# A change to a kernel

A Trainium2 kernel in Tile. Each change is traced through the code before it is run; then its result is given, and at the end why.

## The inputs

From the reference program:

~~~python
D_MODEL = 2048
BATCH = 1
SEQ = 256
DEPTH = 1
NORM_EPS = 1e-5
DILATED_CONFIGS = ((128, 1), (512, 4), (2048, 16))
N_ATTN_GROUPS = 3
ATTN_HEADS_PER_GROUP = 8
ATTN_HEAD_DIM = 128
ATTN_WIDTH = N_ATTN_GROUPS * ATTN_HEADS_PER_GROUP * ATTN_HEAD_DIM
ATTN_OUT_WIDTH = ATTN_HEADS_PER_GROUP * ATTN_HEAD_DIM
ATTN_BLOCK = 128
ROPE_DIMS = ATTN_HEAD_DIM // 4
ROPE_THETA = 500000.0
SSD_INNER = 2 * D_MODEL
SSD_HEAD_DIM = 64
SSD_HEADS = SSD_INNER // SSD_HEAD_DIM
SSD_GROUPS = 8
SSD_HEADS_PER_GROUP = SSD_HEADS // SSD_GROUPS
SSD_STATE = 128
SSD_CONV = 4
SSD_CHUNK = 128
SSD_CONV_CH = SSD_INNER + 2 * SSD_GROUPS * SSD_STATE
N_BRANCHES = 2
SPLIT_SIZES = (ATTN_WIDTH, ATTN_WIDTH, ATTN_WIDTH, ATTN_OUT_WIDTH, SSD_INNER, SSD_CONV_CH, SSD_HEADS, N_BRANCHES * D_MODEL)
D_IN_PROJ = sum(SPLIT_SIZES)
kernel_name = "hybrid_dilated_attn_ssd_gated_block"
_drawn_inputs = setup_inputs
def setup_inputs(seed: int = 0) -> dict:
    key = jax.random.key(seed)
    ks = jax.random.split(key, 16)
    f32 = jnp.float32
    x = jax.random.normal(ks[0], (BATCH, SEQ, D_MODEL), f32)
    positions = (jnp.arange(SEQ, dtype=jnp.int32)[None, :]
                 + jax.random.randint(ks[1], (BATCH, 1), 0, 4096, dtype=jnp.int32))
    norm_w = 1.0 + 0.02 * jax.random.normal(ks[2], (DEPTH, D_MODEL), f32)
    w_in = jax.random.normal(ks[3], (DEPTH, D_MODEL, D_IN_PROJ), f32) * D_MODEL ** -0.5
    conv_w = jax.random.normal(ks[4], (DEPTH, SSD_CONV, SSD_CONV_CH), f32) * SSD_CONV ** -0.5
    conv_b = 0.02 * jax.random.normal(ks[5], (DEPTH, SSD_CONV_CH), f32)
    dt0 = jnp.exp(jax.random.uniform(ks[6], (DEPTH, SSD_HEADS), f32, math.log(1e-3), math.log(1e-1)))
    dt_bias = dt0 + jnp.log(-jnp.expm1(-dt0))
    a_log = jnp.log(jax.random.uniform(ks[7], (DEPTH, SSD_HEADS), f32, 1.0, 16.0))
    d_skip = 1.0 + 0.02 * jax.random.normal(ks[8], (DEPTH, SSD_HEADS), f32)
    ssd_norm_w = 1.0 + 0.02 * jax.random.normal(ks[9], (DEPTH, SSD_INNER), f32)
    w_attn_br = jax.random.normal(ks[10], (DEPTH, ATTN_OUT_WIDTH, D_MODEL), f32) * ATTN_OUT_WIDTH ** -0.5
    w_ssd_br = jax.random.normal(ks[11], (DEPTH, SSD_INNER, D_MODEL), f32) * SSD_INNER ** -0.5
    gate_b = 0.02 * jax.random.normal(ks[12], (DEPTH, N_BRANCHES, D_MODEL), f32)
    w_out = jax.random.normal(ks[13], (DEPTH, D_MODEL, D_MODEL), f32) * D_MODEL ** -0.5
    final_norm_w = 1.0 + 0.02 * jax.random.normal(ks[14], (D_MODEL,), f32)
    return {"x": x, "positions": positions, "norm_w": norm_w, "w_in": w_in, "conv_w": conv_w,
            "conv_b": conv_b, "dt_bias": dt_bias, "a_log": a_log, "d_skip": d_skip,
            "ssd_norm_w": ssd_norm_w, "w_attn_br": w_attn_br, "w_ssd_br": w_ssd_br,
            "gate_b": gate_b, "w_out": w_out, "final_norm_w": final_norm_w}
def setup_inputs(seed=0):
    import zlib
    import numpy as np
    out = dict(_drawn_inputs(seed))
    spreads = {}
    factors = {'norm_w': 3.643,
     'conv_b': 15.256,
     'd_skip': 64.0,
     'ssd_norm_w': 28.891,
     'gate_b': 8.0,
     'final_norm_w': 7.75}
    for name, (base, spread) in spreads.items():
        noise = np.random.default_rng([zlib.crc32(name.encode()), seed]).standard_normal(out[name].shape)
        drawn = base * np.exp(spread * noise) if base else spread * noise
        out[name] = jnp.asarray(drawn.astype(out[name].dtype))
    for name, factor in factors.items():
        out[name] = (out[name] * factor).astype(out[name].dtype)
    return out
~~~

## The kernel

This version passes the check below.

~~~python
import math
from contextlib import ExitStack
import numpy as np
import concourse.bacc as bacc
import concourse.bass as bass
import concourse.tile as tile
from concourse import mybir
from concourse.bass_utils import run_bass_kernel_spmd
from concourse.masks import make_identity
from concourse._compat import with_exitstack
F32 = mybir.dt.float32
FR = mybir.dt.float32r
BF = mybir.dt.bfloat16
I32 = mybir.dt.int32
AF = mybir.ActivationFunctionType
OP = mybir.AluOpType
PSUM = bass.MemoryType.PSUM
P = 128
S = 256
DM = 2048
KT = DM // P
HEADS = 8
NG = 3
HD = 128
GROUPS = 8
GH = 8
SSD_HEADS = GROUPS * GH
ROT = 32
CONV = 4
EPS = 1e-5
SCALE = HD ** -0.5
NEG = -1e30
C1 = 6.28125
C2 = 1.93500518798828125e-3
C3 = 3.0133989639580249786376953125e-07
C4 = 2.0 * math.pi - C1 - C2 - C3
ROUND = 12582912.0
PI_LOW = 3.1415925
HALF = 2048.0
WARM = 14
@with_exitstack
def block_kernel(ctx: ExitStack, tc: tile.TileContext, a: dict, out: bass.AP):
    nc = tc.nc
    act, dve, pe, sp, pool = nc.scalar, nc.vector, nc.tensor, nc.sync, nc.gpsimd
    consts = ctx.enter_context(tc.tile_pool(name="consts", bufs=1))
    big = ctx.enter_context(tc.tile_pool(name="big", bufs=1))
    wts = ctx.enter_context(tc.tile_pool(name="wts", bufs=2))
    work = ctx.enter_context(tc.tile_pool(name="work", bufs=1))
    psum = ctx.enter_context(tc.tile_pool(name="psum", bufs=1, space=PSUM))
    cs_dram = nc.dram_tensor("cs_rows", (SSD_HEADS, S), F32, kind="Internal").ap()
    def ps(name, cols, bufs):
        return psum.tile([P, cols], F32, name=name, bufs=bufs)
    def ps_main():
        return ps("mm", 512, 4)
    def ps_tp():
        return ps("tp", 512, 2)
    def ps_o():
        return ps("po", 512, 1)
    def ps_sc():
        return ps("sc", 512, 1)
    def w_tile(name, cols, bufs):
        return work.tile([P, cols], F32, name=name, bufs=bufs)
    def g1():
        return w_tile("g1", 256, 5)
    def s1():
        return w_tile("s1", 256, 3)
    def small(name, eng=pool):
        t = consts.tile(list(a[name].shape), F32, name=name + "_sb")
        eng.dma_start(t, a[name])
        return t
    def every_row(dst, name, eng=pool):
        src = a[name]
        eng.dma_start(dst, bass.AP(tensor=src.tensor, offset=src.offset, ap=[[0, dst.shape[0]], [1, src.shape[1]]]))
    pending = []
    def step(n=2):
        for _ in range(n):
            if pending:
                try:
                    next(pending[0])
                except StopIteration:
                    pending.pop(0)
    def flush():
        while pending:
            step()
    def weights(src):
        cols = src.free_size()
        with tc.high_priority(offset=100000):
            raw = wts.tile([P, 1024], F32, name="raw", bufs=4)
            hi = wts.tile([P, 1024], FR, name="hi", bufs=4)
            lo = wts.tile([P, 1024], FR, name="lo", bufs=4)
            sp.dma_start(raw[:, :cols], src)
            act.copy(hi[:, :cols], raw[:, :cols])
            dve.tensor_sub(lo[:, :cols], raw[:, :cols], hi[:, :cols].bitcast(F32))
        return hi, lo
    def project(src, rhs, n=KT):
        step()
        pt = ps_main()
        for k in range(n):
            if k % 8 == 0:
                hi, lo = weights(src[:, k:k + 8].rearrange("p k c -> p (k c)"))
            w = slice(k % 8 * P, (k % 8 + 1) * P)
            pe.matmul(pt, hi[:, w], rhs[:, k].rearrange("p a t -> p (a t)"), start=k == 0, stop=False)
            pe.matmul(pt[:, :S], lo[:, w], rhs[:, k, 0], start=False, stop=k == n - 1)
        return pt
    def evac(dst, pt, scale=1.0, bias=None):
        tmp = g1()
        if bias is not None:
            act.activation(tmp, pt[:, S:], AF.Identity, bias=bias)
            dve.tensor_add(dst, pt[:, :S], tmp)
        elif scale != 1.0:
            act.mul(tmp, pt[:, S:], scale)
            dve.scalar_tensor_tensor(dst, pt[:, :S], scale, tmp, op0=OP.mult, op1=OP.add)
        else:
            act.copy(tmp, pt[:, S:])
            dve.tensor_add(dst, pt[:, :S], tmp)
    def silu_half(dst, half):
        th = g1()
        act.activation(th, half, AF.Tanh)
        dve.scalar_tensor_tensor(dst, th, 1.0, half, op0=OP.add, op1=OP.mult)
    def split(dst, src):
        act.copy(dst[:, 0], src)
        dve.tensor_sub(dst[:, 1], src, dst[:, 0].bitcast(F32))
    with tc.high_priority(offset=100000):
        nw = small("norm_w", sp)
    ones = consts.tile([P, P], F32, name="ones")
    dve.memset(ones, 1.0)
    ident = consts.tile([P, P], F32, name="ident")
    make_identity(nc, ident)
    warm = ps_main()
    for _ in range(WARM):
        pe.matmul(warm[:, :P], ones, ones, start=True, stop=True)
    xs = big.tile([P, KT, 2, S], FR, name="xs")
    xw = big.tile([P, KT, S], F32, name="xw", tag="ysum")
    xsq = big.tile([P, KT, S], F32, name="xsq", tag="oT")
    xu = big.tile([P, KT, 2, S], FR, name="xu", tag="ym")
    def load_x(i):
        k = slice(2 * i, 2 * i + 2)
        with tc.high_priority(offset=100000):
            sp.dma_start(xw[:, k], a["xT"][:, k])
        act.activation(xsq[:, k], xw[:, k], AF.Square)
        if i:
            pool.tensor_add(xsq[:, 0:2], xsq[:, 0:2], xsq[:, k])
        with tc.high_priority(offset=100000):
            for kk in range(2 * i, 2 * i + 2):
                dve.tensor_scalar(xw[:, kk], xw[:, kk], nw[:, kk:kk + 1], None, op0=OP.mult)
            act.copy(xu[:, k, 0], xw[:, k])
            dve.tensor_sub(xu[:, k, 1], xw[:, k], xu[:, k, 0].bitcast(F32))
    def rsqrt_mean(dst, total, n, tmp, tmp2):
        dve.tensor_scalar(tmp, total, 1.0 / n, EPS, op0=OP.mult, op1=OP.add)
        act.activation(tmp2, tmp, AF.Sqrt)
        dve.reciprocal(dst, tmp2)
        dve.tensor_mul(tmp2, dst, dst)
        dve.tensor_mul(tmp2, tmp2, tmp)
        dve.tensor_scalar(tmp2, tmp2, -0.5, 1.5, op0=OP.mult, op1=OP.add)
        dve.tensor_mul(dst, dst, tmp2)
    H = SSD_HEADS
    NV = NG * HD
    def apart(v):
        return v.rearrange("p (a h) -> p h a", h=2)
    def value_product(src, rhs, n, before=None):
        pv = [ps_main(), ps_main()]
        for kc in range(8):
            if before is not None:
                before(kc)
            hi, lo = weights(src[kc])
            for k in range(2):
                kk = kc * 2 + k
                w = slice(k * n, (k + 1) * n)
                x_hi, x_lo = apart(rhs[:, kk, 0]), apart(rhs[:, kk, 1])
                for t in range(2):
                    pe.matmul(pv[t][:, :n], x_hi[:, t], hi[:, w], start=kk == 0, stop=False)
                    pe.matmul(pv[t][:, :n], x_hi[:, t], lo[:, w], start=False, stop=False)
                    pe.matmul(pv[t][:, :n], x_lo[:, t], hi[:, w], start=False, stop=kk == KT - 1)
        return pv
    def values(pv, scale=1.0):
        v = w_tile("v", 2 * NV, 1).rearrange("p (t c) -> p t c", t=2)
        for t in range(2):
            act.mul(v[:, t], pv[t][:, :NV], scale if isinstance(scale, float) else scale[t])
        return v
    tok = consts.tile([P, 5, H], F32, name="tok")
    dt_b = consts.tile([P, H], F32, name="dt_b")
    every_row(dt_b, "dt_bias")
    a_neg = small("a_log")
    pv0 = value_product(a["w_v0"], xu, NV + H, before=load_x)
    pool.tensor_add(xsq[:, 0], xsq[:, 0], xsq[:, 1])
    tot = ps_o()
    for t in range(2):
        pe.matmul(tot[:, t:t + 1], apart(xsq[:, 0])[:, t], ones[:, :1], start=True, stop=True)
    rcol = work.tile([P, 6], F32, name="rcol")
    rsqrt_mean(rcol[:, 0:2], tot[:, 0:2], DM, rcol[:, 2:4], rcol[:, 4:6])
    rstd_ps = ps_tp()
    for t in range(2):
        pe.matmul(rstd_ps[:, t * P:(t + 1) * P], rcol[:, t:t + 1].to_broadcast([P, P]), ident, start=True, stop=True)
    rstd = w_tile("prev", 512, 1)[:, :S]
    act.copy(apart(rstd), rstd_ps[:, :S].rearrange("p (h a) -> p h a", h=2))
    def normalize():
        for i in range(4):
            k = slice(4 * i, 4 * i + 4)
            dve.tensor_mul(xw[:, k], xw[:, k], rstd[:, None, :].to_broadcast([P, 4, S]))
            act.copy(xs[:, k, 0], xw[:, k])
            dve.tensor_sub(xs[:, k, 1], xw[:, k], xs[:, k, 0].bitcast(F32))
            yield
    v0 = values(pv0, [rcol[:, 0:1], rcol[:, 1:2]])
    xv = w_tile("cb", S + P, 1)[:, :2 * H]
    for t in range(2):
        dve.scalar_tensor_tensor(xv[:, t * H:(t + 1) * H], pv0[t][:, NV:NV + H], rcol[:, t:t + 1], dt_b,
                                 op0=OP.mult, op1=OP.add)
    oT = big.tile([P, HEADS, 2, S], FR, name="oT", tag="oT")
    def step_sizes():
        scratch = w_tile("eight", GH * S, 1)
        e, r, s2, pol = (scratch[:, i * P:(i + 1) * P] for i in range(4))
        dve.scalar_tensor_tensor(e, xv, -1.0, xv, op0=OP.mult, op1=OP.max)
        act.activation(e, e, AF.Exp, scale=-1.0)
        dve.tensor_scalar(r, e, 2.0, None, op0=OP.add)
        dve.reciprocal(r, r)
        dve.tensor_mul(r, r, e)
        dve.tensor_mul(s2, r, r)
        dve.tensor_scalar(pol, s2, 2.0 / 15.0, None, op0=OP.mult)
        yield
        for n in (13, 11, 9, 7, 5, 3):
            dve.scalar_tensor_tensor(pol, pol, 2.0 / n, s2, op0=OP.add, op1=OP.mult)
        dve.scalar_tensor_tensor(pol, pol, 2.0, r, op0=OP.add, op1=OP.mult)
        dve.scalar_tensor_tensor(e, xv, 0.0, pol, op0=OP.max, op1=OP.add)
        act.activation(a_neg, a_neg, AF.Exp)
        dve.tensor_scalar(a_neg, a_neg, -1.0, None, op0=OP.mult)
        yield
        dp = ps_tp()
        for t in range(2):
            pe.transpose(dp[:H, t * P:(t + 1) * P], e[:, t * H:(t + 1) * H], ident)
        dt, cs, da, ex = (scratch[:H, 768 + i * S:768 + (i + 1) * S] for i in range(4))
        act.copy(apart(dt), dp[:H, :S].rearrange("p (h a) -> p h a", h=2))
        yield
        dve.tensor_scalar(da, dt, a_neg, None, op0=OP.mult)
        for c in range(2):
            ch = slice(c * P, (c + 1) * P)
            dve.tensor_tensor_scan(cs[:, ch], ones[:H], da[:, ch], 0.0, op0=OP.mult, op1=OP.add)
        pool.dma_start(cs_dram, cs)
        dve.tensor_scalar(ex[:, :P], cs[:, :P], -1.0, cs[:, P - 1:P], op0=OP.mult, op1=OP.add)
        yield
        t = ps_tp()
        for i, src in enumerate((dt[:, :P], dt[:, P:], cs[:, :P], cs[:, P:], ex[:, :P])):
            pe.transpose(t[:, i * H:(i + 1) * H], src, ident[:H, :H])
        act.copy(tok, t[:, :5 * H].rearrange("p (i h) -> p i h", h=H))
        yield
    def room(name):
        return consts.tile(list(a[name].shape), F32, name=name + "_sb")
    freq, sign, tri, conv_w, conv_b, d_col, ssd_nw, gate_b = late = [
        room(n) for n in ("inv_freq", "sign", "tri", "conv_w", "conv_b", "d_col", "ssd_norm_w", "gate_b")]
    mask = consts.tile([P, 2 * 512], BF, name="mask")
    def after_start(t):
        pool.tensor_copy(t, rcol[:, 0:1])
    def constants():
        mask_f = w_tile("cme", GH * P, 1)
        for t in (conv_w[:, 0, 0:1], conv_b[:, 0:1], mask_f[:, 0:1]):
            after_start(t)
        for t, n in zip(late, ("inv_freq", "sign", "tri", "conv_w", "conv_b", "d_col", "ssd_norm_w", "gate_b")):
            pool.dma_start(t, a[n])
        pool.dma_start(mask_f, a["mask"])
        yield
        act.mul(conv_w, conv_w, 0.5)
        act.mul(conv_b, conv_b, 0.5)
        act.copy(mask, mask_f)
        yield
    cosb = consts.tile([ROT, S], F32, name="cosb")
    sinb = consts.tile([ROT, S], F32, name="sinb")
    def angles():
        pi = work.tile([ROT, S], I32, name="pos_i", tag="za")
        every_row(pi, "pos")
        ang, n, nh = (s1()[:ROT] for _ in range(3))
        dve.tensor_copy(ang, pi)
        dve.tensor_scalar(ang, ang, freq, None, op0=OP.mult)
        dve.tensor_scalar(n, ang, 1.0 / (2.0 * math.pi), ROUND, op0=OP.mult, op1=OP.add)
        dve.tensor_scalar(n, n, ROUND, None, op0=OP.subtract)
        dve.tensor_scalar(nh, n, 1.0 / HALF, ROUND, op0=OP.mult, op1=OP.add)
        dve.tensor_scalar(nh, nh, ROUND, HALF, op0=OP.subtract, op1=OP.mult)
        dve.tensor_sub(n, n, nh)
        yield
        for c in (C1, C2, C3, C4):
            dve.scalar_tensor_tensor(ang, nh, -c, ang, op0=OP.mult, op1=OP.add)
            dve.scalar_tensor_tensor(ang, n, -c, ang, op0=OP.mult, op1=OP.add)
        dve.tensor_scalar(ang, ang, PI_LOW, -PI_LOW, op0=OP.min, op1=OP.max)
        act.activation(sinb, ang, AF.Sin)
        act.activation(cosb, ang, AF.Sin, scale=0.5)
        dve.tensor_scalar(sinb, sinb, sign, None, op0=OP.mult)
        dve.tensor_mul(cosb, cosb, cosb)
        dve.tensor_scalar(cosb, cosb, -2.0, 1.0, op0=OP.mult, op1=OP.add)
        yield
    sq_sum = consts.tile([P, S], F32, name="sq_sum")
    def ssd_stream(g):
        xbc = w_tile("six", 6 * S, 2).rearrange("p (i t) -> p i t", t=S)
        for i in range(6):
            ct = g * 4 + i if i < 4 else 32 + (i - 4) * GROUPS + g
            pt = project(a["w_xbc"][ct], xs)
            xc = work.tile([P, S + CONV - 1], F32, name="xc", bufs=2)
            dve.memset(xc[:, :CONV - 1], 0.0)
            evac(xc[:, CONV - 1:], pt)
            acc = g1()
            act.activation(acc, xc[:, CONV - 1:], AF.Identity, bias=conv_b[:, ct:ct + 1],
                           scale=conv_w[:, ct, CONV - 1:CONV])
            for j in range(CONV - 1):
                dve.scalar_tensor_tensor(acc, xc[:, j:j + S], conv_w[:, ct, j:j + 1], acc,
                                         op0=OP.mult, op1=OP.add)
            silu_half(xbc[:, i], acc)
        flush()
        zs = w_tile("four", 4 * S, 1).rearrange("p (i t) -> p i t", t=S)
        for i in range(4):
            pt = project(a["w_z"][8 + g * 4 + i], xs)
            zh = g1()
            evac(zh, pt, scale=0.5)
            silu_half(zs[:, i], zh)
        return xbc, zs
    def ssd_side(g, xbc, zs):
        hs = slice(g * GH, (g + 1) * GH)
        b, c = xbc[:, 4], xbc[:, 5]
        csb = w_tile("eight", GH * S, 1).rearrange("p (j t) -> p j t", t=S)
        pool.dma_start(csb, bass.AP(tensor=cs_dram.tensor, offset=cs_dram.offset + g * GH * S,
                                    ap=[[0, P], [S, GH], [1, S]]))
        cb_ps = ps_o()
        pe.matmul(cb_ps[:, :S], b[:, :P], c, start=True, stop=True)
        pe.matmul(cb_ps[:, S:S + P], b[:, P:], c[:, P:], start=True, stop=True)
        cb = w_tile("cb", S + P, 1)
        dve.tensor_mul(cb[:, :P], cb_ps[:, :P], tri)
        dve.tensor_mul(cb[:, S:], cb_ps[:, S:S + P], tri)
        act.copy(cb[:, P:S], cb_ps[:, P:S])
        yield
        xdt = w_tile("xdt", 2 * 512, 1).rearrange("p (c f) -> p c f", c=2)
        heads = lambda v: v.rearrange("p (j e) -> p j e", e=64)
        for ch in range(2):
            t = ps_tp()
            for i in range(4):
                pe.transpose(t[:, i * P:(i + 1) * P], xbc[:, i, ch * P:(ch + 1) * P], ident)
            dve.tensor_mul(heads(xdt[:, ch]), heads(t), tok[:, ch, hs, None].to_broadcast([P, GH, 64]))
            yield
        m1 = w_tile("cme", GH * P, 1).rearrange("p (j l) -> p j l", l=P)
        for dst, src, col, lo in ((m1, csb[:, :, P:], 3, S), (csb[:, :, :P], csb[:, :, :P], 2, 0),
                                  (csb[:, :, P:], csb[:, :, P:], 4, P)):
            for j in range(GH):
                bias = tok[:, col, g * GH + j:g * GH + j + 1]
                if col == 4:
                    act.activation(dst[:, j], src[:, j], AF.Exp, bias=bias)
                else:
                    act.activation(dst[:, j], src[:, j], AF.Relu, bias=bias, scale=-1.0)
            if col != 4:
                act.activation(dst, dst, AF.Exp, scale=-1.0)
            dve.tensor_mul(dst, dst, cb[:, None, lo:lo + P].to_broadcast([P, GH, P]))
            yield
        for i in range(4):
            y = ps_o() if i % 2 else ps_sc()
            for h in range(2):
                j = 2 * i + h
                e = slice(j * 64, (j + 1) * 64)
                rows = slice(h * 64, (h + 1) * 64)
                pe.matmul(y[rows, :S], xdt[:, 0, e], csb[:, j], start=True, stop=False)
                pe.matmul(y[rows, P:S], xdt[:, 1, e], m1[:, j], start=False, stop=True)
            ct = g * 4 + i
            yz = s1()
            dve.scalar_tensor_tensor(yz, xbc[:, i], d_col[:, ct:ct + 1], y[:, :S], op0=OP.mult, op1=OP.add)
            dve.tensor_mul(yz, yz, zs[:, i])
            if ct == 0:
                act.activation(sq_sum, yz, AF.Square)
            else:
                q = s1()
                act.activation(q, yz, AF.Square)
                dve.tensor_add(sq_sum, sq_sum, q)
            dst = ym[:, ct % KT]
            act.mul(dst[:, 0], yz, ssd_nw[:, ct:ct + 1])
            dve.scalar_tensor_tensor(dst[:, 1], yz, ssd_nw[:, ct:ct + 1], dst[:, 0].bitcast(F32),
                                     op0=OP.mult, op1=OP.subtract)
            yield
    swap = [(i + ROT // 2) % ROT for i in range(ROT)]
    def head_stream(h):
        src = xs if h else xu
        qk = w_tile("six", 6 * S, 2).rearrange("p (i t) -> p i t", t=S)
        for g in range(NG):
            for i, base in ((g, 0), (NG + g, NG * HEADS)):
                pt = project(a["w_qk"][base + g * HEADS + h], src)
                dst = qk[:, i].rearrange("p (h a) -> p h a", h=2)
                tmp = g1()
                act.copy(tmp, pt[:, S:])
                if h:
                    dve.tensor_add(dst, apart(pt[:, :S]), apart(tmp))
                else:
                    dve.tensor_add(tmp, pt[:, :S], tmp)
                    dve.tensor_mul(dst, apart(tmp), apart(rstd))
        flush()
        zh = g1()
        evac(zh, project(a["w_z"][h], src), scale=0.5)
        if h == 0:
            dve.tensor_mul(zh, zh, rstd)
        za = w_tile("za", S, 1)
        silu_half(za, zh)
        v = v0 if h == 0 else values(value_product(a["w_v"][h - 1], xs, NV))
        return qk, za, v
    def head_side(h, qk, za, v):
        both = w_tile("eight", GH * S, 1)
        sw = both[:ROT, :6 * S].rearrange("p (i t) -> p i t", t=S)
        rot = qk[:ROT]
        dve.stream_shuffle(sw, rot, swap)
        dve.tensor_mul(sw, sw, sinb[:, None, :].to_broadcast([ROT, 6, S]))
        dve.tensor_mul(rot, rot, cosb[:, None, :].to_broadcast([ROT, 6, S]))
        dve.tensor_add(rot, rot, sw)
        yield
        probs = w_tile("cme", 2 * 512, 1)
        pT = w_tile("xdt", 2 * 512, 1)
        o = ps_o()
        for t in range(2):
            tk = slice(t * P, (t + 1) * P)
            sc = ps_sc()
            pe.matmul(sc[:, :S], qk[:, 0, tk], qk[:, NG], start=True, stop=True)
            for g in (1, 2):
                pe.matmul(sc[:, (g + 1) * P:(g + 2) * P], qk[:, g, tk], qk[:, NG + g, tk], start=True, stop=True)
            p = probs[:, t * 512:(t + 1) * 512]
            st = work.tile([P, 4], F32, name="st", bufs=2)
            dve.tensor_tensor_reduce(p, sc, mask[:, t * 512:(t + 1) * 512], -SCALE, 3e38, op0=OP.add, op1=OP.min,
                                     accum_out=st[:, 0:1])
            act.activation(p, p, AF.Exp, bias=st[:, 0:1], scale=-1.0, accum_out=st[:, 1:2])
            dve.reciprocal(st[:, 2:3], st[:, 1:2])
            dve.tensor_scalar(p, p, st[:, 2:3], None, op0=OP.mult)
            yield
            tp = ps_tp()
            for i in range(4):
                pe.transpose(tp[:, i * P:(i + 1) * P], p[:, i * P:(i + 1) * P], ident)
            pt = pT[:, t * 512:(t + 1) * 512]
            act.copy(pt, tp)
            yield
        for t in range(2):
            for i, (kt, g) in enumerate(((0, 0), (1, 0), (t, 1), (t, 2))):
                pe.matmul(o[:, t * P:(t + 1) * P], v[:, kt, g * HD:(g + 1) * HD],
                          pT[:, t * 512 + i * P:t * 512 + (i + 1) * P], start=i == 0, stop=i == 3)
        oz = s1()
        dve.tensor_mul(apart(oz), o[:, :S].rearrange("p (h a) -> p h a", h=2), apart(za))
        split(oT[:, h], oz)
        yield
    def ssd_project(half):
        for m in range(KT):
            pt = project(a["w_ssd"][half, m], ym)
            tmp = g1()
            act.copy(tmp, pt[:, S:])
            if half:
                dve.tensor_add(ysum[:, m], ysum[:, m], tmp)
                dve.tensor_add(ysum[:, m], ysum[:, m], pt[:, :S])
            else:
                dve.tensor_add(ysum[:, m], pt[:, :S], tmp)
    def run_ssd(g):
        pending.append(ssd_side(g, *ssd_stream(g)))
    def run_head(h):
        pending.append(head_side(h, *head_stream(h)))
    pending += [normalize(), constants(), step_sizes(), angles()]
    run_head(0)
    ysum = big.tile([P, KT, S], F32, name="ysum", tag="ysum")
    ym = big.tile([P, KT, 2, S], FR, name="ym", tag="ym")
    for g in range(4):
        run_ssd(g)
    for h in range(1, 4):
        run_head(h)
    ssd_project(0)
    flush()
    for g in range(4, 8):
        run_ssd(g)
    for h in range(4, 8):
        run_head(h)
    flush()
    rs = consts.tile([P, S], F32, name="rs")
    tot2 = ps_o()
    pe.matmul(tot2[:, :S], ones, sq_sum, start=True, stop=True)
    rsqrt_mean(rs, tot2[:, :S], 2 * DM, g1(), g1())
    ssd_project(1)
    for m in range(KT):
        th = []
        for br in range(2):
            i = br * KT + m
            lg = g1()
            evac(lg, project(a["w_gate"][i], xs), bias=gate_b[:, i:i + 1])
            act.activation(lg, lg, AF.Tanh, scale=0.5)
            th.append(lg)
        ya = g1()
        evac(ya, project(a["w_attn"][m], oT, HEADS))
        dve.scalar_tensor_tensor(ya, th[0], 1.0, ya, op0=OP.add, op1=OP.mult)
        ys = ysum[:, m]
        dve.tensor_mul(ys, ys, rs)
        dve.scalar_tensor_tensor(ys, th[1], 1.0, ys, op0=OP.add, op1=OP.mult)
        dve.tensor_add(ya, ya, ys)
        act.mul(ym[:, m, 0], ya, 0.5)
        dve.scalar_tensor_tensor(ym[:, m, 1], ya, 0.5, ym[:, m, 0].bitcast(F32), op0=OP.mult, op1=OP.subtract)
    fw = w_tile("eight", DM, 1)
    every_row(fw, "final_norm_w")
    hres = big.tile([P, 2, DM], F32, name="hres", tag="ysum")
    ss = consts.tile([P, 2, 10], F32, name="ss")
    NB = 5
    edges = [0, 512, 1024, 1536, 1792, 2048]
    def out_block(nb, t, pt, xres):
        cols = slice(edges[nb], edges[nb + 1])
        n = cols.stop - cols.start
        dve.tensor_add(hres[:, t, cols], pt[:, :n], xres[:, t, :n])
        sqt = w_tile("prev", 512, 1)
        act.activation(sqt[:, :n], hres[:, t, cols], AF.Square, accum_out=ss[:, t, nb:nb + 1])
        dve.tensor_mul(hres[:, t, cols], hres[:, t, cols], fw[:, cols])
    def out_norm(t):
        rsqrt_mean(ss[:, t, 6:7], ss[:, t, 5:6], DM, ss[:, t, 7:8], ss[:, t, 8:9])
        for i in range(4):
            cols = slice(i * 512, (i + 1) * 512)
            if i % 2:
                act.mul(hres[:, t, cols], hres[:, t, cols], ss[:, t, 6:7])
            else:
                dve.tensor_scalar(hres[:, t, cols], hres[:, t, cols], ss[:, t, 6:7], None, op0=OP.mult)
            sp.dma_start(out[t * P:(t + 1) * P, cols], hres[:, t, cols])
    def residual(nb):
        n = edges[nb + 1] - edges[nb]
        xres = w_tile("cme", 4 * S, 1).rearrange("p (t c) -> p t c", t=2)
        pool.dma_start(xres[:, :, :n], a["x"].rearrange("(t p) d -> p t d", p=P)[:, :, edges[nb]:edges[nb + 1]])
        return xres
    for nb in range(NB - 1):
        n = edges[nb + 1] - edges[nb]
        xres = residual(nb)
        po = [ps_main(), ps_main()]
        per = 1024 // n
        for kk in range(KT):
            if kk % per == 0:
                hi, lo = weights(a[f"w_out{nb}"][kk // per])
            w = slice(kk % per * n, (kk % per + 1) * n)
            for t in range(2):
                tk = slice(t * P, (t + 1) * P)
                pe.matmul(po[t][:, :n], ym[:, kk, 0, tk], hi[:, w], start=kk == 0, stop=False)
                pe.matmul(po[t][:, :n], ym[:, kk, 0, tk], lo[:, w], start=False, stop=False)
                pe.matmul(po[t][:, :n], ym[:, kk, 1, tk], hi[:, w], start=False, stop=kk == KT - 1)
        for t in range(2):
            out_block(nb, t, po[t], xres)
    nb = NB - 1
    n = edges[nb + 1] - edges[nb]
    xres = residual(nb)
    wl = big.tile([P, 2, KT, n], FR, name="wl", tag="xs")
    for i in range(4):
        raw = wts.tile([P, 1024], F32, name="raw", bufs=4)
        sp.dma_start(raw, a[f"w_out{nb}"][i])
        k = slice(4 * i, 4 * i + 4)
        r3 = raw.rearrange("p (k c) -> p k c", k=4)
        act.copy(wl[:, 0, k], r3)
        dve.tensor_sub(wl[:, 1, k], r3, wl[:, 0, k].bitcast(F32))
    for t in range(2):
        tk = slice(t * P, (t + 1) * P)
        pt = ps_main()
        for kk in range(KT):
            pe.matmul(pt[:, :n], ym[:, kk, 0, tk], wl[:, 0, kk], start=kk == 0, stop=False)
            pe.matmul(pt[:, :n], ym[:, kk, 0, tk], wl[:, 1, kk], start=False, stop=False)
            pe.matmul(pt[:, :n], ym[:, kk, 1, tk], wl[:, 0, kk], start=False, stop=kk == KT - 1)
        out_block(nb, t, pt, xres)
        dve.tensor_reduce(ss[:, t, 5:6], ss[:, t, :NB], axis=mybir.AxisListType.X, op=OP.add)
        out_norm(t)
def layouts(x, positions, norm_w, w_in, conv_w, conv_b, dt_bias, a_log, d_skip, ssd_norm_w,
            w_attn_br, w_ssd_br, gate_b, w_out, final_norm_w):
    c = np.ascontiguousarray
    x, w = np.asarray(x)[0], np.asarray(w_in)[0]
    def blocks(cols):
        return c(cols.reshape(KT, P, -1, P).transpose(2, 1, 0, 3))
    sizes = (3072, 3072, 3072, 1024, 4096, 6144, SSD_HEADS, 2 * DM)
    q0, k0, v0, za0, zs0, xbc0, dt0, g0 = np.cumsum((0,) + sizes[:-1]).tolist()
    wv = w[:, v0:za0].reshape(8, 2, P, NG, HEADS, HD).transpose(4, 0, 2, 1, 3, 5).reshape(HEADS, 8, P, 2, NG * HD)
    wdt = w[:, dt0:g0].reshape(8, 2, P, SSD_HEADS).transpose(0, 2, 1, 3)
    def per_channel(v):
        return c(np.asarray(v).reshape(-1, P).T)
    key = np.arange(P)
    order = np.arange(S).reshape(-1, 2).T.reshape(-1)
    def mask(half):
        t = order[half * P:(half + 1) * P]
        d = t[:, None] - order[None, :]
        e = t[:, None] - t[None, :]
        rows = [np.where((d >= 0) & (d <= 128), 0.0, NEG)]
        rows += [np.where((e >= 0) & (e % dil == 0), 0.0, NEG) for dil in (4, 16)]
        return np.concatenate(rows, 1).astype(np.float32)
    half = ROT // 2
    freq = (500000.0 ** (-np.arange(half) / half)).astype(np.float32)
    wo = np.asarray(w_out)[0]
    edges = [0, 512, 1024, 1536, 1792, 2048]
    blocks_out = {}
    for i in range(5):
        n = edges[i + 1] - edges[i]
        blocks_out[f"w_out{i}"] = c(wo[:, edges[i]:edges[i + 1]].reshape(-1, 1024 // n, P, n).transpose(0, 2, 1, 3)
                                    .reshape(-1, P, 1024))
    return {
        **blocks_out,
        "xT": c(x.T.reshape(KT, P, S).transpose(1, 0, 2)),
        "x": c(x),
        "pos": c(np.asarray(positions).reshape(1, S)[:, order]),
        "norm_w": per_channel(np.asarray(norm_w)[0]),
        "w_qk": blocks(w[:, q0:v0]),
        "w_v0": c(np.concatenate([wv[0], wdt], -1).reshape(8, P, -1)),
        "w_v": c(wv[1:].reshape(HEADS - 1, 8, P, -1)),
        "w_z": blocks(w[:, za0:xbc0]),
        "w_xbc": blocks(w[:, xbc0:dt0]),
        "w_gate": blocks(w[:, g0:]),
        "conv_w": c(np.asarray(conv_w)[0].reshape(CONV, -1, P).transpose(2, 1, 0)),
        "conv_b": per_channel(np.asarray(conv_b)[0]),
        "dt_bias": np.asarray(dt_bias).reshape(1, -1),
        "a_log": np.asarray(a_log).reshape(-1, 1),
        "d_col": per_channel(np.repeat(np.asarray(d_skip)[0], 64)),
        "ssd_norm_w": per_channel(np.asarray(ssd_norm_w)[0]),
        "w_attn": c(np.asarray(w_attn_br)[0].reshape(HEADS, P, KT, P).transpose(2, 1, 0, 3)),
        "w_ssd": c(np.asarray(w_ssd_br)[0].reshape(2, KT, P, KT, P).transpose(0, 3, 2, 1, 4)),
        "gate_b": per_channel(np.asarray(gate_b)[0]),
        "final_norm_w": np.asarray(final_norm_w).reshape(1, DM),
        "tri": (key[None, :] >= key[:, None]).astype(np.float32),
        "mask": np.concatenate([mask(0), mask(1)], 1),
        "inv_freq": np.concatenate([freq, freq])[:, None].astype(np.float32),
        "sign": np.repeat(np.array([-1.0, 1.0], np.float32), half)[:, None],
    }
def build(arrays):
    nc = bacc.Bacc("TRN2", target_bir_lowering=False, num_devices=1)
    a = {n: nc.dram_tensor(n, v.shape, mybir.dt.from_np(v.dtype), kind="ExternalInput").ap()
         for n, v in arrays.items()}
    out = nc.dram_tensor("out", (S, DM), F32, kind="ExternalOutput").ap()
    with tile.TileContext(nc) as tc:
        block_kernel(tc, a, out)
    return nc
def kernel(**inputs):
    arrays = layouts(**inputs)
    nc = build(arrays)
    r = run_bass_kernel_spmd(nc, [arrays], core_ids=[0])
    return np.asarray(r.results[0]["out"]).reshape(1, S, DM)
~~~

## The check

Each version is built for the chip and then run in the instruction-level simulator with its race detector on. The run must end, and the outputs must be finite and agree with the reference within bounds. A version can fail by a data race, a semaphore race, a deadlock, NaN or inf, wrong values, a read of memory that it has not written, or a refusal by the build. The simulator fills memory that was never written with NaN and refuses most reads of bytes that still belong to an earlier tile. Tile gives a tile its slot at its first write; tiles of one tag take their slots in the order in which the code first writes them, while other ready work may be reordered; a deadlock over slots is found when the kernel is built.

## Change 1, to the kernel above

~~~diff
--- before.py
+++ after.py
@@ -188,11 +188,12 @@
         pe.matmul(tot[:, t:t + 1], apart(xsq[:, 0])[:, t], ones[:, :1], start=True, stop=True)
     rcol = work.tile([P, 6], F32, name="rcol")
     rsqrt_mean(rcol[:, 0:2], tot[:, 0:2], DM, rcol[:, 2:4], rcol[:, 4:6])
-    rstd_ps = ps_tp()
-    for t in range(2):
-        pe.matmul(rstd_ps[:, t * P:(t + 1) * P], rcol[:, t:t + 1].to_broadcast([P, P]), ident, start=True, stop=True)
     rstd = w_tile("prev", 512, 1)[:, :S]
-    act.copy(apart(rstd), rstd_ps[:, :S].rearrange("p (h a) -> p h a", h=2))
+    def rstd_rows():
+        t = ps_tp()
+        for i in range(2):
+            pe.matmul(t[:, i * P:(i + 1) * P], rcol[:, i:i + 1].to_broadcast([P, P]), ident, start=True, stop=True)
+        act.copy(apart(rstd), t[:, :S].rearrange("p (h a) -> p h a", h=2))
     def normalize():
         for i in range(4):
             k = slice(4 * i, 4 * i + 4)
@@ -224,6 +225,7 @@
         act.activation(a_neg, a_neg, AF.Exp)
         dve.tensor_scalar(a_neg, a_neg, -1.0, None, op0=OP.mult)
         yield
+        yield
         dp = ps_tp()
         for t in range(2):
             pe.transpose(dp[:H, t * P:(t + 1) * P], e[:, t * H:(t + 1) * H], ident)
@@ -236,6 +238,8 @@
             dve.tensor_tensor_scan(cs[:, ch], ones[:H], da[:, ch], 0.0, op0=OP.mult, op1=OP.add)
         pool.dma_start(cs_dram, cs)
         dve.tensor_scalar(ex[:, :P], cs[:, :P], -1.0, cs[:, P - 1:P], op0=OP.mult, op1=OP.add)
+        yield
+        yield
         yield
         t = ps_tp()
         for i, src in enumerate((dt[:, :P], dt[:, P:], cs[:, :P], cs[:, P:], ex[:, :P])):
@@ -301,7 +305,8 @@
                 dve.scalar_tensor_tensor(acc, xc[:, j:j + S], conv_w[:, ct, j:j + 1], acc,
                                          op0=OP.mult, op1=OP.add)
             silu_half(xbc[:, i], acc)
-        flush()
+        if g:
+            flush()
         zs = w_tile("four", 4 * S, 1).rearrange("p (i t) -> p i t", t=S)
         for i in range(4):
             pt = project(a["w_z"][8 + g * 4 + i], xs)
@@ -374,6 +379,8 @@
         for g in range(NG):
             for i, base in ((g, 0), (NG + g, NG * HEADS)):
                 pt = project(a["w_qk"][base + g * HEADS + h], src)
+                if h == 0 and i == 0:
+                    rstd_rows()
                 dst = qk[:, i].rearrange("p (h a) -> p h a", h=2)
                 tmp = g1()
                 act.copy(tmp, pt[:, S:])
@@ -399,7 +406,8 @@
         dve.tensor_mul(sw, sw, sinb[:, None, :].to_broadcast([ROT, 6, S]))
         dve.tensor_mul(rot, rot, cosb[:, None, :].to_broadcast([ROT, 6, S]))
         dve.tensor_add(rot, rot, sw)
-        yield
+        for _ in range(4):
+            yield
         probs = w_tile("cme", 2 * 512, 1)
         pT = w_tile("xdt", 2 * 512, 1)
         o = ps_o()
@@ -417,12 +425,16 @@
             dve.reciprocal(st[:, 2:3], st[:, 1:2])
             dve.tensor_scalar(p, p, st[:, 2:3], None, op0=OP.mult)
             yield
+            yield
+        for t in range(2):
+            p = probs[:, t * 512:(t + 1) * 512]
             tp = ps_tp()
             for i in range(4):
                 pe.transpose(tp[:, i * P:(i + 1) * P], p[:, i * P:(i + 1) * P], ident)
             pt = pT[:, t * 512:(t + 1) * 512]
             act.copy(pt, tp)
             yield
+        yield
         for t in range(2):
             for i, (kt, g) in enumerate(((0, 0), (1, 0), (t, 1), (t, 2))):
                 pe.matmul(o[:, t * P:(t + 1) * P], v[:, kt, g * HD:(g + 1) * HD],
@@ -445,8 +457,9 @@
         pending.append(ssd_side(g, *ssd_stream(g)))
     def run_head(h):
         pending.append(head_side(h, *head_stream(h)))
-    pending += [normalize(), constants(), step_sizes(), angles()]
+    pending += [normalize(), angles(), constants()]
     run_head(0)
+    pending.append(step_sizes())
     ysum = big.tile([P, KT, S], F32, name="ysum", tag="ysum")
     ym = big.tile([P, KT, 2, S], FR, name="ym", tag="ym")
     for g in range(4):
~~~

### Trace

1. The hunks in order.
 - The two `pe.matmul` calls into `rstd_ps` and the `act.copy` into `rstd` move into a function `rstd_rows()`. Tags touched: PSUM "tp" and SBUF "prev".
 - `step_sizes` gains one yield before `dp` and two before `t`.
 - `ssd_stream` flushes only `if g:`. Tag "four" is the one allocated next.
 - `head_stream` calls `rstd_rows()` after the first `project` when `h == 0 and i == 0`.
 - `head_side` yields four times after rope. It yields twice per softmax half, transposes both halves in a second loop, and yields once more before the value products.
 - `pending` becomes `[normalize(), angles(), constants()]`, and `step_sizes()` is appended after `run_head(0)`. Tags "eight", "cme", "cb", "za" and "s1" are used in a new order.

2. Producer of `rstd`. After the change, `rstd = w_tile("prev", 512, 1)[:, :S]` only names a tile. A slot comes at the first write, and the only writer is now `act.copy(apart(rstd), t[:, :S]...)` inside `rstd_rows`. The other "prev" tile, `sqt` in `out_block`, comes at the end of the kernel. The question is whether every reader of `rstd` is issued after that call.

3. Readers of `rstd`. There are three: `normalize` with `dve.tensor_mul(xw[:, k], xw[:, k], rstd[:, None, :].to_broadcast([P, 4, S]))`, `head_stream(0)` with `dve.tensor_mul(dst, apart(tmp), apart(rstd))`, and `dve.tensor_mul(zh, zh, rstd)`. The last two follow the call in program order: the `i == 0` trip calls `rstd_rows()` before its `dst` lines, and `i == 0` occurs once, at g = 0 of the first pair.

4. `normalize`, run by hand. `pending += [normalize(), angles(), constants()]` precedes `run_head(0)`. `run_head(0)` evaluates `head_stream(0)`, whose first trip runs `pt = project(a["w_qk"][base + g * HEADS + h], src)`. The first line of `project` is `step()`, with n = 2.
 - Tick 1: `pending[0]` is `normalize`, and `next` runs its body up to the first yield. That is i = 0, k = 0..3: the multiply of `xw[:, 0:4]` by `rstd`, then `xs[:, 0:4]` hi and lo.
 - Tick 2: i = 1, k = 4..7, the same reads.
 - Only then does `project` take `ps_main()`, issue its matmuls and return, and only then does `if h == 0 and i == 0: rstd_rows()` run.
 - The second project (ticks 3 and 4) handles k = 8..15, after the write.

5. Whether something could still put the write in front. `rstd_rows` is called from no other place, and `value_product` uses no `step`. Dependencies follow the order in which the code issues accesses, so a later `act.copy` is at most a write after these reads. It is not a producer for them. Reordering cannot turn it into one, since the read comes first in the code. Ticks 1 and 2 therefore read 256 columns per partition of "prev" before any write, with no earlier tile of that tag holding a slot. This happens on every schedule. The values, if any were read, would be NaN in `xw` and so in `xs` for k tiles 0..7.

6. Step order in the rest of head 0. `normalize` costs 4 yields plus a stop, so 5 ticks; `angles` 3; `constants` 3; 11 in all. Six projects give 12 ticks, then `flush()`. `sinb`, `cosb`, `mask`, `conv_w` and `conv_b` are thus issued before `head_side(0)` and before `ssd_stream(0)`. `pos_i` under "za" precedes the head's `za`, and `mask_f` under "cme" precedes `probs`. This part is in order.

7. `step_sizes` after head 0. The queue is `[head_side(0), step_sizes]`. `head_side` now yields 4 + 4 + 2 + 1 + 1 = 12 times, so 13 ticks; `step_sizes` yields 8 times, so 9 ticks; 22 together. `ssd_stream(0)` gives 6 × 2 + 4 × 2 = 20 ticks. Does `ssd_side(0)` then read `tok` or `cs_dram` too soon? The queue is first in, first out: `tok` is written at tick 21, in `ssd_stream(1)`, and `ssd_side(0)` starts after tick 22. The `cs_dram` write is in the fifth segment, tick 18. The order holds.

8. Slots in that order. "eight" goes `both`, `scratch`, `csb`, each issued after the previous tile's last reader, given that queue. `xv` under "cb" is last read in `step_sizes`, before `cb`. "six" has two slots: `qk` of head 0 and `xbc` of group 0. Group 1's `xbc` follows the end of `head_side(0)` at tick 13.

9. The flush skipped at g = 0. `zs` has one slot and group 0 is its first tile, so nothing is left to drain for "four". Groups from 1 on still flush before `zs`, after which `ssd_side(g-1)` has been issued whole. Closed.

10. Two-loop softmax. `p` is rebuilt as the same slice of `probs`, 512 columns per half. Each half has its own `tp` from two "tp" slots, and `pT` is complete before the value products. `o` is written only in the last segment. The extra yields add no access. TensorE output to PSUM and its evacuation by ScalarE keep the operand kinds of the earlier code, and the Trainium skill allows ScalarE to read PSUM.

11. Weighing. The late hunks hold up. The moved write of `rstd` falls behind the two `normalize` segments that the first `project` drives through `step()`, and that is certain on every schedule. The forecast is a read of a tile never written; a NaN in the output would be a consequence of the same read.

Verdict before the run: it reads memory that it has not written, or goes out of bounds (chance of passing: 3 in 100).

### Result

The version read memory that it had not written, or went out of bounds.

~~~text
RuntimeError: Attempt to read data for sbuf tensor prev_316 (id: 41) accessed memory that's uninitialized
~~~

## Trying a fix

Step 4 found it: `prev_316` is `rstd`, read uninitialized by `normalize` in ticks 1 and 2. Step 6 overlooks the same slip: `angles()` reads `freq` and `sign` before `constants()` loads them. Moving `constants()` first cures both, since it fills ticks 1 to 3 without `rstd`.

~~~diff
--- before.py
+++ after.py
@@ -458,5 +458,5 @@
     def run_head(h):
         pending.append(head_side(h, *head_stream(h)))
-    pending += [normalize(), angles(), constants()]
+    pending += [constants(), normalize(), angles()]
     run_head(0)
     pending.append(step_sizes())
~~~

The first project now runs only `constants()`, which reads `rcol`; `rstd_rows()` follows, and `normalize` starts at tick 4. `angles()` takes ticks 9 to 11, after `freq` and `sign` are loaded, so 11 of 12 ticks still precede the flush. Tiles of "za" and "cme" keep their order. The remaining risk is a slot cycle or an early read in the delayed `step_sizes`, though its tick 21 write of `tok` precedes `ssd_side(0)`. Chance of passing: 90 in 100.

The patched version passed the check.

The run confirms that the patched version passes; it was not run on a chip. The patch cures both early reads by order alone and keeps every delay of the change. It gives up `normalize()` as head of the queue and the place of `angles()` ahead of `constants()`. Calling `rstd_rows()` before the first `project` would mend `rstd` too, but undo its delay. The early read of `freq` and `sign` was never run alone.

## Why change 1 failed

The deciding rule comes from the code and the check: a read takes only what earlier-issued code wrote. The first two ticks run inside `project`, before it returns, so the generator segments that these two ticks run must not need `rstd`. Before the change the copy into `rstd` stood ahead of `run_head(0)`.

The same rule holds for `freq` and `sign`: their loads must be issued before `angles()` reads them, as the old queue order had it.

A chip would be harmed too: eight of the sixteen k tiles of `xw` would be multiplied by leftover SBUF bytes.

The trace in hindsight. The forecast was right, and step 4 decided it. The counts of steps 6 and 7 hold: 5 + 3 + 3 = 11 ticks, 13 + 9 = 22, `tok` at tick 21, `cs_dram` at tick 18, and 20 ticks in `ssd_stream(0)`.

Step 6 is false where it says "This part is in order." `angles()` takes ticks 6 to 8 and reads `freq` and `sign`, while `constants()` starts their loads at tick 9. Step 11 repeats it: "The late hunks hold up"; the reordered `pending` list does not. The trace missed this second fault; the patched version does not have it, since `constants()` again precedes `angles()`.

The result agrees with step 5: reordering did not bring the write forward.

To carry over. When a write moves into a call placed after a function that advances queued generators, count which generator segments that function issues first and what they read. When the queue itself is reordered, list for each generator the tiles it reads that another generator in the list writes, and keep each write ahead of its reads.
